# Rescheduling of the last merged-transpose splits, the first output block's joins and the residual reload in the output-projection stage

A Trainium2 kernel in raw Bass, reviewed for correctness before it was run.

## The reference

~~~python
import jax, jax.numpy as jnp
from jax import lax
import numpy as np
D_MODEL = 2048
BATCH = 1
SEQ = 256
DEPTH = 1
HEAD_DIM = 128
N_SB_HEADS = 8
N_DSA_HEADS = 8
N_IDX_HEADS = 16
IDX_DIM = 64
ROPE_THETA = 500000.0
ROPE_DIM = HEAD_DIM // 4
IDX_ROPE_DIM = IDX_DIM // 4
MAX_TOPK = 256
D_FF = 5632
CONV_WIDTH = 3
Q_BLOCK = 128
EPS = 1e-6
SB_W = N_SB_HEADS * HEAD_DIM
DSA_W = N_DSA_HEADS * HEAD_DIM
IDX_QW = N_IDX_HEADS * IDX_DIM
IN_SPLITS = (SB_W, SB_W, SB_W, DSA_W, DSA_W, DSA_W, IDX_QW, IDX_DIM, N_IDX_HEADS, D_MODEL, D_MODEL)
IN_COLS = sum(IN_SPLITS)
IN_OFFSETS = tuple(int(v) for v in np.cumsum(IN_SPLITS)[:-1])
kernel_name = "hybrid_stickbreak_dsa_convffn"
def rms_norm(x, g):
    xf = x.astype(jnp.float32)
    y = xf * lax.rsqrt(jnp.mean(xf * xf, axis=-1, keepdims=True) + EPS)
    return (y * g.astype(jnp.float32)).astype(x.dtype)
def partial_rope(x, positions, rot_dim):
    half = rot_dim // 2
    freqs = ROPE_THETA ** (-jnp.arange(0, rot_dim, 2, dtype=jnp.float32) / rot_dim)
    ang = positions.astype(jnp.float32)[..., None] * freqs
    cos = jnp.cos(ang)[:, :, None, :].astype(x.dtype)
    sin = jnp.sin(ang)[:, :, None, :].astype(x.dtype)
    x1, x2, rest = x[..., :half], x[..., half:rot_dim], x[..., rot_dim:]
    return jnp.concatenate([x1 * cos - x2 * sin, x1 * sin + x2 * cos, rest], axis=-1)
def to_blocks(a):
    b, s = a.shape[:2]
    return a.reshape(b, s // Q_BLOCK, Q_BLOCK, *a.shape[2:]).swapaxes(0, 1)
def from_blocks(a):
    nb, b, qb = a.shape[:3]
    return a.swapaxes(0, 1).reshape(b, nb * qb, *a.shape[3:])
def stick_breaking_attention(q, k, v):
    S = q.shape[1]
    scale = HEAD_DIM ** -0.5
    key_pos = jnp.arange(S)
    starts = jnp.arange(S // Q_BLOCK, dtype=jnp.int32) * Q_BLOCK
    def block(args):
        qb, start = args
        z = jnp.einsum('bqhd,bshd->bhqs', qb, k).astype(jnp.float32) * scale
        t = start + jnp.arange(Q_BLOCK)
        mask = key_pos[None, :] < t[:, None]
        log_beta = jax.nn.log_sigmoid(z)
        log_1mb = jnp.where(mask, jax.nn.log_sigmoid(-z), 0.0)
        suffix = lax.cumsum(log_1mb, axis=3, reverse=True) - log_1mb
        a = jnp.where(mask, jnp.exp(log_beta + suffix), 0.0)
        return jnp.einsum('bhqs,bshd->bqhd', a.astype(v.dtype), v)
    out = lax.map(block, (to_blocks(q), starts))
    return from_blocks(out)
def indexed_sparse_attention(q, k, v, iq, ik, iw, topk):
    B, S = q.shape[:2]
    scale = HEAD_DIM ** -0.5
    idx_scale = IDX_DIM ** -0.5 * N_IDX_HEADS ** -0.5
    key_pos = jnp.arange(S)
    bidx = jnp.arange(B)[:, None, None]
    starts = jnp.arange(S // Q_BLOCK, dtype=jnp.int32) * Q_BLOCK
    def block(args):
        qb, iqb, iwb, start = args
        t = start + jnp.arange(Q_BLOCK)
        sc = jnp.einsum('bqhd,bsd->bqhs', iqb, ik).astype(jnp.float32)
        score = jnp.einsum('bqhs,bqh->bqs', jax.nn.relu(sc), iwb.astype(jnp.float32) * idx_scale)
        causal = key_pos[None, :] <= t[:, None]
        score = jnp.where(causal[None], score, -jnp.inf)
        _, sel = lax.top_k(score, topk)
        valid = sel <= t[None, :, None]
        k_sel = k[bidx, sel]
        v_sel = v[bidx, sel]
        logits = jnp.einsum('bqhd,bqkhd->bhqk', qb, k_sel).astype(jnp.float32) * scale
        logits = jnp.where(valid[:, None], logits, -jnp.inf)
        p = jax.nn.softmax(logits, axis=-1)
        return jnp.einsum('bhqk,bqkhd->bqhd', p.astype(v.dtype), v_sel)
    out = lax.map(block, (to_blocks(q), to_blocks(iq), to_blocks(iw), starts))
    return from_blocks(out)
def causal_depthwise_conv(u, w, b):
    C = u.shape[-1]
    y = lax.conv_general_dilated(u, w[:, None, :].astype(u.dtype), window_strides=(1,),
                                 padding=[(CONV_WIDTH - 1, 0)],
                                 dimension_numbers=('NWC', 'WIO', 'NWC'),
                                 feature_group_count=C)
    return y + b
def setup_inputs(seed: int = 0) -> dict:
    key = jax.random.key(seed)
    ks = jax.random.split(key, 13)
    f32 = jnp.float32
    x = jax.random.normal(ks[0], (BATCH, SEQ, D_MODEL), f32)
    positions = jnp.broadcast_to(jnp.arange(SEQ, dtype=jnp.int32), (BATCH, SEQ))
    attn_norm_g = 1.0 + 0.02 * jax.random.normal(ks[1], (D_MODEL,), f32)
    w_in = jax.random.normal(ks[2], (D_MODEL, IN_COLS), f32) * D_MODEL ** -0.5
    q_norm_g = 1.0 + 0.02 * jax.random.normal(ks[3], (HEAD_DIM,), f32)
    k_norm_g = 1.0 + 0.02 * jax.random.normal(ks[4], (HEAD_DIM,), f32)
    w_branch = jax.random.normal(ks[5], (SB_W + DSA_W, D_MODEL), f32) * SB_W ** -0.5
    w_out = jax.random.normal(ks[6], (D_MODEL, D_MODEL), f32) * D_MODEL ** -0.5
    ffn_norm_g = 1.0 + 0.02 * jax.random.normal(ks[7], (D_MODEL,), f32)
    w_up = jax.random.normal(ks[8], (D_MODEL, 2 * D_FF), f32) * D_MODEL ** -0.5
    conv_w = jax.random.normal(ks[9], (CONV_WIDTH, 2 * D_FF), f32) * CONV_WIDTH ** -0.5
    conv_b = 0.01 * jax.random.normal(ks[10], (2 * D_FF,), f32)
    w_down = jax.random.normal(ks[11], (D_FF, D_MODEL), f32) * D_FF ** -0.5
    return {"x": x, "positions": positions, "attn_norm_g": attn_norm_g, "w_in": w_in,
            "q_norm_g": q_norm_g, "k_norm_g": k_norm_g, "w_branch": w_branch, "w_out": w_out,
            "ffn_norm_g": ffn_norm_g, "w_up": w_up, "conv_w": conv_w, "conv_b": conv_b,
            "w_down": w_down}
def reference(x, positions, attn_norm_g, w_in, q_norm_g, k_norm_g, w_branch, w_out,
              ffn_norm_g, w_up, conv_w, conv_b, w_down):
    B, S, _ = x.shape
    topk = min(MAX_TOPK, S // 4)
    for _layer in range(DEPTH):
        h = rms_norm(x, attn_norm_g)
        proj = h @ w_in
        (q_sb, k_sb, v_sb, q_ds, k_ds, v_ds, q_ix, k_ix, w_ix, g_sb, g_ds) = jnp.split(proj, IN_OFFSETS, axis=-1)
        heads = lambda a, n, d: a.reshape(B, S, n, d)
        o_sb = stick_breaking_attention(heads(q_sb, N_SB_HEADS, HEAD_DIM),
                                        heads(k_sb, N_SB_HEADS, HEAD_DIM),
                                        heads(v_sb, N_SB_HEADS, HEAD_DIM)).reshape(B, S, SB_W)
        qd = partial_rope(rms_norm(heads(q_ds, N_DSA_HEADS, HEAD_DIM), q_norm_g), positions, ROPE_DIM)
        kd = partial_rope(rms_norm(heads(k_ds, N_DSA_HEADS, HEAD_DIM), k_norm_g), positions, ROPE_DIM)
        vd = heads(v_ds, N_DSA_HEADS, HEAD_DIM)
        iq = partial_rope(heads(q_ix, N_IDX_HEADS, IDX_DIM), positions, IDX_ROPE_DIM)
        ik = partial_rope(k_ix[:, :, None, :], positions, IDX_ROPE_DIM)[:, :, 0, :]
        o_ds = indexed_sparse_attention(qd, kd, vd, iq, ik, w_ix, topk).reshape(B, S, DSA_W)
        merged = (jax.nn.sigmoid(g_sb) * (o_sb @ w_branch[:SB_W])
                  + jax.nn.sigmoid(g_ds) * (o_ds @ w_branch[SB_W:]))
        x = x + merged @ w_out
        h = rms_norm(x, ffn_norm_g)
        u = causal_depthwise_conv(h @ w_up, conv_w, conv_b)
        gate, val = jnp.split(u, 2, axis=-1)
        x = x + (jax.nn.silu(gate) * val) @ w_down
    return x
_drawn_inputs = setup_inputs
def setup_inputs(seed=0):
    import zlib
    import numpy as np
    out = dict(_drawn_inputs(seed))
    spreads = {}
    factors = {'attn_norm_g': 3.152, 'q_norm_g': 8.0, 'k_norm_g': 8.0, 'ffn_norm_g': 3.947, 'conv_b': 8.0}
    for name, (base, spread) in spreads.items():
        noise = np.random.default_rng([zlib.crc32(name.encode()), seed]).standard_normal(out[name].shape)
        drawn = base * np.exp(spread * noise) if base else spread * noise
        out[name] = __import__('jax').numpy.asarray(drawn.astype(out[name].dtype))
    for name, factor in factors.items():
        out[name] = (out[name] * factor).astype(out[name].dtype)
    return out
~~~

## The kernel before

This version passed the check below.

Parts that the change does not touch are left out, as marked.

~~~python
import math
from collections import namedtuple
import numpy as np
import concourse.bass as bass
from concourse import mybir
from contextlib import ExitStack
def hybrid_layer(nc, x, positions, attn_norm_g, w_in, q_norm_g, k_norm_g, w_branch, w_out,
                 ffn_norm_g, w_up, conv_w, conv_b, w_down, out):
    f32 = mybir.dt.float32
    f32r = mybir.dt.float32r
    i32 = mybir.dt.int32
    ACT = mybir.ActivationFunctionType
    ALU = mybir.AluOpType
    AX = mybir.AxisListType
    ds = bass.ds
    P = 128
    S, D = x.shape[1], x.shape[2]
    TH = S // P
    KT = D // P
    HD = 128
    NH = 8
    NI, ID = 16, 64
    FF = w_down.shape[0]
    FT = FF // P
    TOPK = min(256, S // 4)
    EPS = 1e-6
    SCALE = HD ** -0.5
    IDX_SCALE = ID ** -0.5 * NI ** -0.5
    HALF = HD // 4 // 2
    IHALF = ID // 4 // 2
    GRP = 512
    CK = 2
    CPG = KT // CK
    BLOCK = 2 * GRP
    SLOTS = 4
    AHEAD = 3
    NB = 5
    TAIL_AT = 7 * BLOCK
    TAIL = ID + NI
    TAIL_CK = 4
    GATE_AT = TAIL_AT + TAIL
    KEYS = P + S
    C_ROWS = KT // TAIL_CK
    Step = namedtuple("Step", "m pair made chunk raw")
    S_BLOCKS = range(2, NB)
    S_PAIRS = KT // 2 // 2
    ROWS_AT = [C_ROWS, C_ROWS + 2 * CPG]
    for b in S_BLOCKS:
        ROWS_AT.append(ROWS_AT[-1] + 2 * CPG + (2 * S_PAIRS if b > 2 else 0))
    C_HEADS = ROWS_AT[-1] + 2 * CPG + 2 * S_PAIRS
    ROWS_AT.append(C_HEADS)
    C_GATES = C_HEADS + 4 * CPG
    C_BRANCH = C_GATES + 8 * CPG
    C_OUT = C_BRANCH + 4 * CPG
    OUT_SUMMED = 3
    OUT_AT = [C_OUT + (2 * CPG + 2 * OUT_SUMMED) * m for m in range(3)]
    C_UP = OUT_AT[2]
    OUT_BLOCKS = range(NB, NB + 2)
    BLOCK_END = {**{b: ROWS_AT[b + 1] for b in S_BLOCKS}, NB: OUT_AT[1], NB + 1: OUT_AT[2]}
# ... lines 60 to 71 left out
    ROW_ORDER = turns(0, 4, 1, 5, 2, 6, 3, 7)
    OUT_ORDER = [[("plain", 4)] + turns(0, 5, 1, 6, 2, 3) + [("plain", 7)],
                 turns(0, 4, 1, 5, 2, 6) + [("plain", 3), ("plain", 7)]]
    ROW_STEPS = block_steps({b: ROW_ORDER for b in S_BLOCKS}, ROWS_AT[2], 0)
    ROW_RAWS = 2 * len(ROW_STEPS)
    OUT_STEPS = block_steps({b: OUT_ORDER[b - NB] for b in OUT_BLOCKS}, C_OUT, ROW_RAWS)
    OUT_RAWS = 2 * len(OUT_STEPS)
    PART = {s.chunk + k: (s, k) for s in ROW_STEPS + OUT_STEPS
            for k in range(2 if s.made is None else 4)}
    ROW_S = [s for s in ROW_STEPS + OUT_STEPS if s.made is not None]
    OUT_FIRST = OUT_STEPS[1]
    FAR_LAST = {b: [s for s in ROW_S if s.m == b][-1].chunk for b in BLOCK_END}
    ROW_LOADS = ROW_RAWS // (SLOTS + 2)
    ROW_SAVED = (C_HEADS - ROWS_AT[2]) // SLOTS - ROW_LOADS
    OUT_EXTRA = (OUT_RAWS - 2 * SLOTS) // (SLOTS + 2)
    OUT_SAVED = (C_UP - C_OUT) // SLOTS - OUT_EXTRA - 2
    ROW_SLOT = [(q + SLOTS) % (SLOTS + 2) for q in range(ROW_RAWS)]
# ... lines 89 to 94 left out
    ROW_TURN = [first_turn(q)
                + ROW_SLOT[ROW_RAWS if q >= ROW_RAWS else 0:q + 1].count(ROW_SLOT[q])
                for q in range(ROW_RAWS + OUT_RAWS)]
    ROW_BEFORE = [max([o for o in range(ROW_RAWS if q >= ROW_RAWS else 0, q)
                       if ROW_SLOT[o] == ROW_SLOT[q]], default=None)
                  for q in range(ROW_RAWS + OUT_RAWS)]
    INDEX_AT = (-3, 1, 5, 9)
    ROW_JOINS = 8 * len(S_BLOCKS)
    S_COPIES = 4 * len(BLOCK_END)
    S_BATCHES = 2 * S_PAIRS // 2
    NU = FF // GRP
    C_DOWN = C_UP + NU * 2 * CPG
    PAIRS = FT // 2
    Batch = namedtuple("Batch", "pair count whole_at diff_at rest_at hi_at lo_at")
    BATCHES = [Batch(8, 2, (1, 1), (2, 0), (2, 1), (3, 1), (4, 0)),
# ... lines 110 to 113 left out
    SUMMED = [b.pair + j for b in BATCHES for j in range(b.count)]
# ... lines 115 to 130 left out
    STEPS, C_END = down_steps()
    WIDE_FROM = 20
    RAW_SLOT = [q % SLOTS if q < WIDE_FROM else (q - WIDE_FROM) % (SLOTS + 2)
                for q in range(2 * len(STEPS))]
    RAW_TURN = [(C_DOWN // SLOTS - ROW_SAVED - OUT_SAVED if RAW_SLOT[q] < SLOTS
                 else ROW_LOADS + OUT_EXTRA) + RAW_SLOT[:q + 1].count(RAW_SLOT[q])
                for q in range(2 * len(STEPS))]
    RAW_BEFORE = [max([o for o in range(q) if RAW_SLOT[o] == RAW_SLOT[q]], default=None)
                  for q in range(2 * len(STEPS))]
    S_LIST = [s for s in STEPS if s.made is not None]
    S_COUNT = {s: i for i, s in enumerate(S_LIST)}
    S_LAST = [[s for s in S_LIST if s.m == m][-1] for m in range(2)]
    P_END = [STEPS[PAIRS].chunk, C_END]
    ORDER = [["11p1", "12v5", "22v5", "u2", "u3", "11p2", "12v3", "21q4", "22e8", "12u2", "21u3",
# ... lines 145 to 151 left out
    NONCAUSAL, TAKEN, MASKED = -1e38, -3e38, -1e30
    ROUND = 1.5 * 2.0 ** 23
    TWO_PI_A, TWO_PI_B = 6.28125, 0.00193500518798828125
    TWO_PI_C = 2 * math.pi - TWO_PI_A - TWO_PI_B
    SIN_MAX = 3.1415925
    FREQS = [float(np.float32(500000.0) ** np.float32(-i / HALF)) for i in range(HALF)]
    ctx = ExitStack()
    with ctx:
        KB = 1024
        ARENA = 206 * KB
        arena = ctx.enter_context(nc.sbuf_tensor("arena", [P, ARENA // 4], f32))
# ... lines 163 to 166 left out
        def sem(name):
            return ctx.enter_context(nc.semaphore(name))
# ... lines 169 to 243 left out
        FAR_AT = {2: (86, 193, 195, 197), 3: (86, 193, 195, 197), 4: (88, 90, 92, 94),
# ... lines 245 to 286 left out
        banks = [ctx.enter_context(nc.psum_tensor(f"bank{i}", [P, 512], f32)) for i in range(8)]
        A, B = banks[:4], banks[4:]
        DIRECT, PARTIAL = (A, B), (B, A)
        NEAR = {2: B, 3: A, 4: B, 5: A, 6: B}
        FAR = {2: A, 3: B, 4: A, 5: B, 6: A}
        FAR_ORDER = (0, 1, 3, 2)
# ... lines 293 to 454 left out
        def _(sp):
# ... lines 456 to 472 left out
            for b in range(2):
                for g in range(2):
                    load_group(ROWS_AT[b] + g * CPG, w_in, 0,
                               2 * BLOCK + (NB - 1 - b) * BLOCK + g * GRP)
            def load_step(step, w, col):
                for k in range(2):
                    q = step.raw + k
                    slot, old = ROW_SLOT[q], ROW_BEFORE[q]
                    if old is not None:
                        was = (ROW_STEPS + OUT_STEPS)[old // 2]
                        wait_alone(sp, lo_done, was.chunk + old % 2 + 1)
                        if was.made is not None:
                            wait_alone(sp, (sum13_done, sum4_done)[old % 2],
                                       ROW_S.index(was) + 1)
                    elif slot < SLOTS:
                        wait_alone(sp, lo_done, (ROWS_AT[2], C_OUT)[stage(step)] - SLOTS + slot + 1)
# ... lines 489 to 493 left out
            for step in ROW_STEPS:
                load_step(step, w_in, (2 + NB - 1 - step.m) * BLOCK)
            with sp.Fori(0, 4) as g:
                load_group(C_HEADS, w_in, CPG * g, GRP * g)
# ... lines 498 to 501 left out
            for step in OUT_STEPS:
                load_step(step, w_out, (step.m - NB) * BLOCK)
            with sp.Fori(0, NU) as n:
                for b in range(2):
                    load_group(C_UP + b * CPG, w_up, 2 * CPG * n, b * FF + GRP * n)
            for i, step in enumerate(STEPS):
                for k in range(2):
                    q = step.raw + k
# ... lines 510 to 534 left out
        def _(act):
# ... lines 536 to 593 left out
            def chunk_hi(c):
# ... lines 595 to 602 left out
                elif k == 2:
                    src = ssum13[stage(step)]
                    act.wait_ge(sum13_done, ROW_S.index(step) + 1)
                else:
                    src = ssum24[stage(step)]
                    act.wait_ge(sum2_done, ROW_S.index(step) + 1)
                    act.wait_ge(sum4_done, ROW_S.index(step) + 1)
                width = GRP if step.made is not None and k == 0 else 2 * GRP
                act.wait_ge(w_used, c - SLOTS + 1)
# ... lines 612 to 643 left out
            def index_block(i):
                for p, first in enumerate(INDEX_AT):
                    if i == first + 1:
                        act.wait_ge(iqT_full, 1 + p + 1)
# ... lines 648 to 662 left out
            def group_out(b, g):
                for t in range(TH):
                    wait_full(act, tok_full, 2 * b + g, TH, t, ROWS_AT[b] + CPG * (g + 1))
                    act.activation(tok[:, NB - 1 - b, t, g * GRP:(g + 1) * GRP],
                                   A[2 * g + t][:, :], ACT.Copy,
                                   scale=rstd2[:, t:t + 1]).then_inc(tok_done, 1)
            def far_copy(b, i):
                act.activation(far_out[b][i][:, :], FAR[b][i][:, :], ACT.Copy).then_inc(far_copied, 1)
            def near_copy(b, o):
                t, h = o // 2, o % 2
                wait_full(act, down_full, b - 2, 4, o, BLOCK_END[b])
                if b == NB:
                    act.activation(near_out[o][:, :], NEAR[b][o][:, :], ACT.Copy)\
                        .then_inc(near_copied, 1)
                    return
                act.activation(tok[:, NB - 1 - b, t, h * GRP:(h + 1) * GRP], NEAR[b][o][:, :],
                               ACT.Copy, scale=rstd2[:, t:t + 1]).then_inc(tok_done, 1)
            def block_out(c):
                for b, end in BLOCK_END.items():
                    last = FAR_LAST[b]
                    if c == last + 4:
                        act.wait_ge(w_used, last + 1)
                        if b > 2:
                            act.wait_ge(row_joined, 8 * (b - 2))
                        far_copy(b, 0)
                    if c == last + 6:
# ... lines 689 to 691 left out
                    if c == last + 7:
                        act.wait_ge(w_used, last + 4)
                        far_copy(b, 2)
                    if c == end + 2 and b != NB + 1:
                        near_copy(b, 0)
                        near_copy(b, 1)
                    if c == (end + 3 if b != NB - 1 else end + 2) and b != NB + 1:
                        near_copy(b, 2)
                        near_copy(b, 3)
# ... lines 701 to 713 left out
            def heads_body(qk, half):
# ... lines 715 to 726 left out
                for r in range(2):
                    act.wait_ge(qn_T, 2 * i + r + 1)
                    act.activation(qkT[:, ds(NH + 2 * i, 2), r * S:(r + 1) * S],
                                   B[r][:, :].rearrange("p (h s) -> p h s", h=2),
                                   ACT.Copy).then_inc(qkT_done, 1)
            act.wait_ge(row_joined, 8 * 2)
            with act.Fori(0, 2) as qk:
                with act.Fori(0, 2) as half:
                    heads_body(qk, half)
            def gates_body(h):
                for j in range(CPG):
# ... lines 738 to 747 left out
                    if j == 2:
                        act.wait_ge(ntop_done, h + 1)
                        for t, (k0, k1) in enumerate(((0, P), (P, KEYS))):
                            act.activation(prob[:, k0:k1], logit[:, k0:k1], ACT.Exp,
                                           bias=ntop[:, t:t + 1], scale=SCALE,
# ... lines 753 to 773 left out
            with act.Fori(0, NH) as h:
                gates_body(h)
            def merged_hi(n, ct):
                act.wait_ge(mix_done, 4 * n + ct + 1)
                act.activation(mT[:, ds(4 * n + ct, 1), 0:S], br[0][ct][:, :].unsqueeze(1),
                               ACT.Copy).then_inc(mT_hi, 1)
            def branch_body(n, before):
                for j in range(CPG):
                    chunk_hi(C_BRANCH + AHEAD + CPG * n + j)
                    if before and j < 4:
                        merged_hi(n - 1, j)
                    if j in (4, 5):
                        for ct in (2 * j - 8, 2 * j - 7):
                            column_halves(col_full, part_done, A, part, 12 + n,
                                          C_BRANCH + CPG // 2 + CPG * n, [ct])
                    if j in (5, 6):
                        for ct in (2 * j - 10, 2 * j - 9):
                            act.activation(sig[0][ct][:, :].unsqueeze(1),
                                           gates[:, ds(4 * n + ct, 1), :],
                                           ACT.Sigmoid).then_inc(sig_done, 1)
                    if j in (6, 7):
                        for ct in (2 * j - 12, 2 * j - 11):
                            act.activation(sig[1][ct][:, :].unsqueeze(1),
                                           gates[:, ds(KT + 4 * n + ct, 1), :],
                                           ACT.Sigmoid).then_inc(sig_done, 1)
                    if n in (2, 3) and j == 0:
                        left_hi_part(n)
                column_halves(bcol_full, bpart_done, B, partb, n, C_BRANCH + CPG + CPG * n)
            act.wait_ge(col_scaled, 12)
            branch_body(0, False)
            for n in range(1, 4):
                branch_body(n, True)
            def square(n):
                m, h, t = n // 4, n // 2 % 2, n % 2
                act.wait_ge(row_joined, ROW_JOINS + 12 * (m + 1))
                act.wait_ge(ss_done, 2 * TH + n - 1)
                act.activation(junk2[:, t, :], y[:, t, ds(GRP * (2 * m + h), GRP)], ACT.Square,
                               accum_out=ss[:, t, 2 * m + h:2 * m + h + 1]).then_inc(ss_done, 1)
            for c in range(C_OUT + AHEAD, C_UP + AHEAD):
                i = c - AHEAD - C_OUT
                chunk_hi(c)
                if 3 <= i < 7:
                    merged_hi(3, i - 3)
                block_out(c)
                if 18 <= c - OUT_AT[1] < 22:
                    square(c - OUT_AT[1] - 18)
                if c == C_UP + 1:
                    transposed_hi(h2T, KT, 1, range(4), A)
            def gate_half(n, ct):
                wait_full(act, col_full, 16 + n, 4, ct, C_UP + CPG + 2 * CPG * n)
                act.activation(u[0][ct][:, 2:S + 2], A[ct][:, S:2 * S], ACT.Copy)\
                    .then_inc(part_done, 1)
            def val_half(n, ct):
                wait_full(act, bcol_full, 4 + n, 4, ct, C_UP + 2 * CPG + 2 * CPG * n)
                act.activation(u[1][ct][:, 2:S + 2], B[ct][:, S:2 * S], ACT.Copy)\
                    .then_inc(bpart_done, 1)
            def gate_silu(n, ct):
                e = 4 * n + ct
                act.wait_ge(gate_w0, e + 1)
                act.activation(silu[ct][:, :], conv[0][ct % 2][:, :], ACT.Silu,
                               bias=params[:, ds(2 * KT + 3 * 2 * FT + e, 1)])\
                    .then_inc(silu_done, 1)
            def ff_hi(n, ct):
                e = 4 * n + ct
                act.wait_ge(act_done, e + 1)
                act.activation(ffT[:, ds(e, 1), 0:S], conv[1][ct % 2][:, :].unsqueeze(1),
                               ACT.Copy).then_inc(ffT_hi, 1)
            def up_step(n, j):
                if j < 4:
                    val_half(n - 1, j)
                at_ = (3, 5, 7, 9) if n is not NU else (3, 5, 7, 10)
                if j in at_:
                    ff_hi(n - 1, at_.index(j))
            def gate_step(n, j):
                if j < 4:
                    gate_half(n, j)
# ... lines 850 to 882 left out
            def between(i, k):
                for b, batch in enumerate(BATCHES):
                    if batch.hi_at == (i, k):
                        left_hi_part(b, batch.pair)
# ... lines 887 to 907 left out
            def copy_p1(m):
# ... lines 909 to 911 left out
                act.activation(u2_sum[:, :], PARTIAL[m][0][:, :], ACT.Copy).then_inc(far_copied, 1)
            for i, step in enumerate(STEPS):
                if step.made is None:
                    down_plain(i, step)
# ... lines 916 to 920 left out
        def _(dve):
# ... lines 922 to 1018 left out
            def weight_sums(c):
                for n, step in enumerate(ROW_S):
                    first_at = step.chunk - (1 if stage(step) else 2)
                    second_at = step.chunk - (0 if step is OUT_FIRST else 1)
# ... lines 1023 to 1108 left out
            def index_block(i):
                for p, first in enumerate(INDEX_AT):
                    if i == first + 1:
                        dve.wait_ge(iqT_hi, p + 1)
# ... lines 1113 to 1128 left out
            def join(b, i):
                n = b - 2
                one_, five, two, three = far_out[b]
                def into_tok(o, term):
                    t, h = o // 2, o % 2
                    cols = tok[:, NB - 1 - b, t, h * GRP:(h + 1) * GRP]
                    dve.wait_ge(tok_done, 2 + 4 * b + o + 1)
                    dve.scalar_tensor_tensor(cols, term[:, :], rstd2[:, t:t + 1], cols,
                                             ALU.mult, ALU.add).then_inc(row_joined, 1)
                if i == 0:
                    dve.wait_ge(far_copied, 4 * n + 4)
                    dve.tensor_tensor(two[:, :], two[:, :], one_[:, :], ALU.add)\
                        .then_inc(row_joined, 1)
                if i == 1:
                    dve.wait_ge(row_joined, 8 * n + 1)
                    dve.tensor_tensor(three[:, :], three[:, :], two[:, :], ALU.add)\
                        .then_inc(row_joined, 1)
                if i == 2:
                    dve.wait_ge(row_joined, 8 * n + 2)
                    dve.tensor_tensor(two[:, :], five[:, :], two[:, :], ALU.subtract)\
                        .then_inc(row_joined, 1)
                if i == 3:
                    dve.wait_ge(row_joined, 8 * n + 3)
                    dve.tensor_tensor(five[:, :], five[:, :], three[:, :], ALU.subtract)\
                        .then_inc(row_joined, 1)
                if i == 4:
                    into_tok(0, one_)
                if i == 5:
                    into_tok(1, two)
                if i == 6:
                    dve.wait_ge(row_joined, 8 * n + 4)
                    into_tok(2, three)
                if i == 7:
                    into_tok(3, five)
            def joins(c):
                for b in S_BLOCKS:
                    at_ = c - ROWS_AT[b + 1]
                    if b == NB - 1 and at_ == 2:
                        join(b, 0)
                        join(b, 1)
                    if b < NB - 1 and 0 < at_ < 24 and at_ % 6 == 2:
                        join(b, at_ // 6 * 2)
                        join(b, at_ // 6 * 2 + 1)
# ... lines 1172 to 1191 left out
            ROUNDS = TOPK // 8 // 4
# ... lines 1193 to 1200 left out
            def heads_body(qk, half):
                i = 2 * qk + half
                for j in range(CPG):
# ... lines 1204 to 1222 left out
                    if i and j in (0, 2):
                        join(NB - 1, 2 * i + j // 2)
                    if j == 3 or i and j == 5:
                        take(i, j // 4)
# ... lines 1227 to 1272 left out
            with dve.Fori(0, NH) as h:
                gates_body(h)
            def merged_lo(n, ct):
                dve.wait_ge(mT_hi, 4 * n + ct + 1)
                dve.tensor_tensor(mT[:, ds(4 * n + ct, 1), S:2 * S],
# ... lines 1278 to 1280 left out
            def branch_body(n, before):
                for j in range(CPG):
                    c = C_BRANCH + AHEAD + CPG * n + j
                    chunk_lo(c)
                    if before and j < 4:
                        merged_lo(n - 1, j)
                    if before and j == 4:
                        dve.wait_ge(mT_done, 4 * n)
# ... lines 1289 to 1302 left out
            def out_add(m, o, term):
                t, h = o // 2, o % 2
                cols = y[:, t, (2 * m + h) * GRP:(2 * m + h + 1) * GRP]
                dve.tensor_tensor(cols, cols, term, ALU.add).then_inc(row_joined, 1)
            def out_sums(m, n):
                one_, five, two, three = far_out[NB + m]
                before = ROW_JOINS + 12 * m
                if n == 0:
                    dve.wait_ge(far_copied, 4 * (3 + m) + 4)
                    dve.tensor_tensor(two[:, :], two[:, :], one_[:, :], ALU.add)\
                        .then_inc(row_joined, 1)
                    dve.wait_ge(row_joined, before + 1)
                    dve.tensor_tensor(three[:, :], three[:, :], two[:, :], ALU.add)\
                        .then_inc(row_joined, 1)
                if n == 1:
                    dve.wait_ge(x_again, 16 * 4 * (m + 1))
                    dve.wait_ge(row_joined, before + 2)
                    out_add(m, 0, one_[:, :])
                    out_add(m, 2, three[:, :])
                if n == 2:
                    dve.tensor_tensor(two[:, :], five[:, :], two[:, :], ALU.subtract)\
                        .then_inc(row_joined, 1)
                    dve.tensor_tensor(five[:, :], five[:, :], three[:, :], ALU.subtract)\
                        .then_inc(row_joined, 1)
                if n == 3:
                    dve.wait_ge(row_joined, before + 6)
                    out_add(m, 1, two[:, :])
                    out_add(m, 3, five[:, :])
            def out_near(o):
                dve.wait_ge(near_copied, o + 1)
                dve.wait_ge(row_joined, ROW_JOINS + 8)
                out_add(0, o, near_out[o][:, :])
            for c in range(C_OUT + AHEAD, C_UP + AHEAD):
                i = c - AHEAD - C_OUT
                chunk_lo(c)
                if 3 <= i < 7:
                    merged_lo(3, i - 3)
                if i == 7:
                    for b in range(2):
                        for k in range(4):
                            dve.memset(u[b][k][:, 0:2], 0.0).then_inc(pad_zero, 1)
                weight_sums(c)
                for m in range(2):
                    if 0 <= c - FAR_LAST[NB + m] - 7 < 4:
                        out_sums(m, c - FAR_LAST[NB + m] - 7)
                if c - OUT_AT[1] in (16, 17):
                    for o in ((0, 1), (2, 3))[c - OUT_AT[1] - 16]:
                        out_near(o)
                if c == C_UP + 1:
                    transposed_lo(h2T, KT, 1, range(4), A)
                if c == C_UP + 2:
                    dve.wait_ge(row_joined, ROW_JOINS + 20)
                    for o in range(4):
                        wait_full(dve, down_full, 4, 4, o, C_UP)
                        out_add(1, o, NEAR[NB + 1][o][:, :])
            dve.wait_ge(pad_zero, 8)
            def u_sum(b, n, ct):
                ready, full_at, done = ((part_done, 64, col_done), (bpart_done, 16, bcol_done))[b]
                dve.wait_ge(ready, full_at + 4 * n + ct + 1)
                dve.tensor_tensor(u[b][ct][:, 2:S + 2], (A, B)[b][ct][:, 0:S],
                                  u[b][ct][:, 2:S + 2], ALU.add).then_inc(done, 1)
            def neighbours(b, n, ct):
                e = 4 * n + ct
                w2, w1, w0 = ((gate_w2, gate_w1, gate_w0), (val_w2, val_w1, val_w0))[b]
                for k, before, done in ((1, w2, w1), (0, w1, w0)):
                    column = 2 * KT + 2 * FT * k + b * FT
                    dve.wait_ge(before, e + 1)
                    dve.scalar_tensor_tensor(conv[b][ct % 2][:, :], u[b][ct][:, k:k + S],
                                             params[:, ds(column + e, 1)], conv[b][ct % 2][:, :],
                                             ALU.mult, ALU.add).then_inc(done, 1)
            def ff_lo(n, ct):
                e = 4 * n + ct
                dve.wait_ge(ffT_hi, e + 1)
                dve.tensor_tensor(ffT[:, ds(e, 1), S:2 * S], conv[1][ct % 2][:, :].unsqueeze(1),
                                  ffT[:, ds(e, 1), 0:S].bitcast(f32), ALU.subtract)\
                    .then_inc(ffT_done, 1)
            def up_step(n, j):
                if j < 4:
                    u_sum(1, n - 1, j)
                at_ = (4, 6, 8, 10) if n is not NU else (4, 6, 8, 11)
                if j in at_:
                    ff_lo(n - 1, at_.index(j))
                at_ = (1, 3, 5, 7) if n is not NU else (1, 3, 5, 8)
                if j in at_:
                    neighbours(1, n - 1, at_.index(j))
            def gate_step(n, j):
                if j < 4:
# ... lines 1390 to 1469 left out
            def between(i, k):
                for b, batch in enumerate(BATCHES):
                    if batch.whole_at == (i, k):
                        left_whole(b, batch.pair)
# ... lines 1474 to 1525 left out
            def down_summed(i, step):
# ... lines 1527 to 1530 left out
                down_lo(step.chunk + 3, sum24)
            for i, step in enumerate(STEPS):
                if step.made is None:
                    after = STEPS[i + 1] if i + 1 < len(STEPS) else None
# ... lines 1535 to 1558 left out
        def _(pool):
# ... lines 1560 to 1580 left out
            pool.dma_start(qk_gain[:, 1, :], k_norm_g.partition_broadcast(P))\
                .then_inc(gain_in, 16)
            for i, f in enumerate(FREQS):
                pool.memset(freq[:, i:i + 1], f).then_inc(freq_set, 1)
            pool.memset(one[:, :], 1.0).then_inc(scale_set, 1)
# ... lines 1586 to 1605 left out
            rotate(k_ix[:, :, :, 0:2 * IHALF],
                   lambda a, b: tail[:, :, a:b].unsqueeze(2).to_broadcast([P, TH, 2, b - a]),
                   rot_k, cos_i, sin_i, 2, IHALF, kix_b, 3, kix_done)
            for b in range(1, NB):
                q4 = tok[:, NB - 1, :, ds(4 * ID * (b - 1), 4 * ID)]\
                    .rearrange("p t (h d) -> p t h d", h=4)
                pool.wait_ge(tok_done, 2 + (2 if b < 3 else 4))
# ... lines 1613 to 1655 left out
            def head_body(h, more):
# ... lines 1657 to 1663 left out
                wait_alone(pool, pinv_done, h + 1)
                for t, (k0, k1) in enumerate(((0, P), (P, KEYS))):
                    pool.tensor_scalar(prob[:, k0:k1], prob[:, k0:k1], pinv[:, t:t + 1], None,
                                       ALU.mult).then_inc(prob_done, 1)
                if more:
                    pool.wait_ge(logit_full, h + 1)
                    stage_sb(h + 1)
                wait_alone(pool, stick_raw, h + 1)
                pool.affine_select(out=diagonal(stick), in_=diagonal(stick), compare_op=ALU.is_gt,
                                   fill=0.0, base=0, pattern=[[0, 2], [1, P]],
                                   channel_multiplier=-1).then_inc(stick_done, 1)
                if more:
                    stage_ds(h + 1)
            pool.wait_ge(col_scaled, 4)
            pool.wait_ge(qkT_done, 8)
            with pool.Fori(0, NH - 1) as h:
                head_body(h, True)
            head_body(NH - 1, False)
            def mix_body(n):
                for ct in range(4):
                    pool.wait_ge(sig_done, 8 * n + ct + 1)
                    pool.wait_ge(col_done, 48 + 4 * n + ct + 1)
                    pool.tensor_tensor(br[0][ct][:, :], br[0][ct][:, :], sig[0][ct][:, :],
                                       ALU.mult).then_inc(mix_a, 1)
                for ct in range(4):
                    pool.wait_ge(sig_done, 8 * n + 4 + ct + 1)
                    pool.wait_ge(bcol_done, 4 * n + ct + 1)
                    pool.tensor_tensor(br[1][ct][:, :], br[1][ct][:, :], sig[1][ct][:, :],
                                       ALU.mult).then_inc(mix_b, 1)
                    pool.wait_ge(mix_a, 4 * n + ct + 1)
                    pool.wait_ge(mix_b, 4 * n + ct + 1)
                    pool.tensor_tensor(br[0][ct][:, :], br[0][ct][:, :], br[1][ct][:, :],
                                       ALU.add).then_inc(mix_done, 1)
            with pool.Fori(0, 4) as n:
                mix_body(n)
            for m, used in enumerate((C_OUT + 4, OUT_AT[1] + 2)):
                for t in range(TH):
                    for h in range(2):
                        cols = slice(m * BLOCK + h * GRP, m * BLOCK + (h + 1) * GRP)
                        pool.wait_ge(w_used, used + 3 * (2 * t + h))
                        pool.dma_start(y[:, t, cols], x[0, t * P:(t + 1) * P, cols])\
                            .then_inc(x_again, 16)
            def column(first, e):
                return params[:, ds(first + e, 1)].to_broadcast([P, S])
            CONV_B = 2 * KT + 3 * 2 * FT
            def begin(b, n, ct, ready, at_, done):
                e = 4 * n + ct
                if not isinstance(e, int) or e >= 2:
                    pool.wait_ge((silu_done, ffT_done)[b], e - 1)
                pool.wait_ge(ready, at_ + e + 1)
                pool.tensor_tensor(u[b][ct][:, 2:S + 2], u[b][ct][:, 2:S + 2], rms_row[:, :],
                                   ALU.mult).then_inc((gate_scaled, val_scaled)[b], 1)
                pool.wait_ge((gate_scaled, val_scaled)[b], e + 1)
                pool.tensor_tensor(conv[b][ct % 2][:, :], u[b][ct][:, 2:S + 2],
                                   column(2 * KT + 2 * FT * 2 + b * FT, e), ALU.mult)\
                    .then_inc(done, 1)
            def gate_tiles(n):
                for ct in range(4):
                    begin(0, n, ct, col_done, 64, gate_w2)
            def val_tiles(n):
                for ct in range(4):
                    e = 4 * n + ct
                    c = conv[1][ct % 2][:, :]
                    begin(1, n, ct, bcol_done, 16, val_w2)
                    pool.wait_ge(val_w0, e + 1)
                    pool.tensor_tensor(c, c, column(CONV_B + FT, e), ALU.add)\
                        .then_inc(val_bias, 1)
                    pool.wait_ge(val_bias, e + 1)
                    pool.wait_ge(silu_done, e + 1)
                    pool.tensor_tensor(c, c, silu[ct][:, :], ALU.mult).then_inc(act_done, 1)
# ... lines 1734 to 1742 left out
        def _(pe):
            def mm(o, l, r, start, stop):
                return pe.matmul(o, l, r, start=start, stop=stop, skip_group_check=True)
            def rows_chunk(c, slot, src, kts, width, outs, first, last, free, full):
# ... lines 1747 to 1749 left out
                pe.wait_ge(lo_done, c)
                for o, (bank, t, c0, c1) in enumerate(outs):
                    if first and free is not None:
                        free(o)
                    out_ = bank[:, 0:c1 - c0]
                    for j, kt in enumerate(kts):
                        xh = src[:, kt, t * P:(t + 1) * P]
                        xl = src[:, kt, S + t * P:S + (t + 1) * P]
# ... lines 1758 to 1763 left out
            def cols_chunk(c, slot, src, kts, bank, first, last, free, full):
# ... lines 1765 to 1767 left out
                for ct in range(4):
                    if first and free is not None:
                        free(ct)
                    cs = slice(ct * P, (ct + 1) * P)
                    for j, kt in enumerate(kts):
                        if not (first and j == 0):
                            mm(bank[ct][:, 0:S], wl[:, j, cs], src[:, kt, 0:S], False, False)
# ... lines 1775 to 1848 left out
            def after_index(i):
                for p, first in enumerate(INDEX_AT):
                    if i == first:
                        pe.wait_ge(iq_done, 3 * (p + 1))
# ... lines 1853 to 1888 left out
            def row_product(b, bank, c, half, xh, xl, last=False):
                o = banks.index(bank)
                first = (b, o) not in begun
                begun.add((b, o))
                if first and b == 2:
                    if o < 4:
                        pe.wait_ge(tok_done, 2 + 4 + o + 1)
                    else:
                        pe.wait_ge(relu_done, 1 + NI)
                elif first and b == NB:
                    if o < 4:
                        pe.wait_ge(col_done, 60 + o + 1)
                    else:
                        pe.wait_ge(bcol_done, 12 + o - 4 + 1)
                elif first and (o < 4) == (FAR[b - 1] is A):
                    pe.wait_ge(far_copied, 4 * (b - 3) + FAR_ORDER.index(o % 4) + 1)
                elif first and b < NB:
                    pe.wait_ge(tok_done, 2 + 4 * (b - 1) + o % 4 + 1)
                elif first:
# ... lines 1908 to 1916 left out
            def rows_plain(step, last):
                for k in range(2):
# ... lines 1919 to 1930 left out
                    if step is OUT_STEPS[-2] and k == 1:
                        pe.wait_ge(far_copied, S_COPIES)
                        pe.wait_ge(row_joined, ROW_JOINS + 12)
                        transposes(1, range(4), y, A)
            def rows_summed(step, end):
# ... lines 1936 to 1952 left out
            for step in ROW_STEPS:
                if step.made is None:
                    rows_plain(step, step.pair == KT // 2 - 1)
                else:
                    rows_summed(step, step.chunk == FAR_LAST[step.m])
            def heads_body(i):
                def free(ct):
                    pe.wait_ge(col_done, 4 * i - 4 + ct + 1)
                first_group = isinstance(i, int)
                def free0(ct):
                    pe.wait_ge(far_copied, 4 * (len(S_BLOCKS) - 1) + FAR_ORDER.index(ct) + 1)
                for j in range(CPG):
                    cols_chunk(C_HEADS + CPG * i + j + 1, j % SLOTS, hT,
                               range(CK * j, CK * (j + 1)), A, j == 0, j == CPG - 1,
                               free0 if first_group else free, col_full)
                    if j == 7:
                        if first_group:
                            pe.wait_ge(tok_done, 2 + 4 * NB)
                        pe.wait_ge(qn_done, i + 1)
                        pe.wait_ge(qkT_done, 2 * i)
# ... lines 1973 to 2040 left out
            for step in OUT_STEPS:
                if step.made is None:
                    rows_plain(step, step.pair == KT // 2 - 1)
                else:
                    rows_summed(step, step.chunk == FAR_LAST[step.m])
            def up_body(n):
                first_pair = isinstance(n, int)
# ... lines 2048 to 2057 left out
                for b in range(2):
                    for j in range(CPG):
# ... lines 2060 to 2065 left out
                        if first_pair and b == 0 and j < 6:
                            pe.wait_ge(row_joined, ROW_JOINS + (22 if j == 0 else 24))
                            transposes(1, [4 + 2 * j, 5 + 2 * j], y)
                        if first_pair and b == 0 and j == 6:
# ... lines 2070 to 2131 left out
_INS = ["x", "positions", "attn_norm_g", "w_in", "q_norm_g", "k_norm_g", "w_branch", "w_out",
        "ffn_norm_g", "w_up", "conv_w", "conv_b", "w_down"]
def kernel(**inputs):
# ... lines 2135 to 2138 left out
    for name in _INS:
        a = np.ascontiguousarray(inputs[name])
        arrays[f"in_{name}"] = a
        args.append(nc.dram_tensor(f"in_{name}", a.shape, mybir.dt.from_np(a.dtype),
                                   kind="ExternalInput").ap())
    shape = inputs["x"].shape
    out = nc.dram_tensor("out", shape, mybir.dt.float32, kind="ExternalOutput").ap()
# ... lines 2146 to 2149 left out
~~~

## The change

The output stage crowds ScalarE and VectorE work into a few chunks: the last four hi/lo splits of `mT` and the pad memsets into its first chunks, and the Strassen-style joins of the first output block into four consecutive ones. The change moves the splits to chunks just ahead of the products that read them, and moves the pad memsets behind the splits. It also spreads the first block's four join steps over chunks with less VectorE work. Because the join that waits on `x_again` now runs later, the reload of the second half of `x` gets an explicit wait on `row_joined`.

~~~diff
--- before.py
+++ after.py
@@ -811,10 +811,10 @@
                                accum_out=ss[:, t, 2 * m + h:2 * m + h + 1]).then_inc(ss_done, 1)
             for c in range(C_OUT + AHEAD, C_UP + AHEAD):
                 i = c - AHEAD - C_OUT
                 chunk_hi(c)
-                if 3 <= i < 7:
-                    merged_hi(3, i - 3)
+                if i in (7, 8, 11, 12):
+                    merged_hi(3, (7, 8, 11, 12).index(i))
                 block_out(c)
                 if 18 <= c - OUT_AT[1] < 22:
                     square(c - OUT_AT[1] - 18)
                 if c == C_UP + 1:
@@ -1334,18 +1334,18 @@
                 out_add(0, o, near_out[o][:, :])
             for c in range(C_OUT + AHEAD, C_UP + AHEAD):
                 i = c - AHEAD - C_OUT
                 chunk_lo(c)
-                if 3 <= i < 7:
-                    merged_lo(3, i - 3)
-                if i == 7:
+                if i in (8, 9, 12, 13):
+                    merged_lo(3, (8, 9, 12, 13).index(i))
+                if i == 14:
                     for b in range(2):
                         for k in range(4):
                             dve.memset(u[b][k][:, 0:2], 0.0).then_inc(pad_zero, 1)
                 weight_sums(c)
-                for m in range(2):
-                    if 0 <= c - FAR_LAST[NB + m] - 7 < 4:
-                        out_sums(m, c - FAR_LAST[NB + m] - 7)
+                for m, joins_at in enumerate(((7, 10, 16, 22), (7, 8, 9, 10))):
+                    if c - FAR_LAST[NB + m] in joins_at:
+                        out_sums(m, joins_at.index(c - FAR_LAST[NB + m]))
                 if c - OUT_AT[1] in (16, 17):
                     for o in ((0, 1), (2, 3))[c - OUT_AT[1] - 16]:
                         out_near(o)
                 if c == C_UP + 1:
@@ -1696,8 +1696,10 @@
                                        ALU.add).then_inc(mix_done, 1)
             with pool.Fori(0, 4) as n:
                 mix_body(n)
             for m, used in enumerate((C_OUT + 4, OUT_AT[1] + 2)):
+                if m:
+                    pool.wait_ge(row_joined, ROW_JOINS + 3)
                 for t in range(TH):
                     for h in range(2):
                         cols = slice(m * BLOCK + h * GRP, m * BLOCK + (h + 1) * GRP)
                         pool.wait_ge(w_used, used + 3 * (2 * t + h))
~~~

## The check

The check is the build for the chip, then a run in the instruction-level simulator with its race detector on. The run must end, and the outputs must be finite and agree with the reference within bounds. The ways it can end:

A. it passes
B. a data race: two accesses to the same memory (SBUF, PSUM or DRAM) that nothing orders, a PSUM bank conflict among them
C. a semaphore race: a wait that different increments can meet, or an increment or clear that is not ordered with a wait and can change what the wait sees
D. deadlock or hang: instructions wait on each other for ever, whether the build finds the cycle, the simulator stops, or the run times out
E. NaN or inf turns up in an output or on the way
F. wrong values: finite, but they differ from the reference by more than the check allows
G. a read of memory that was never written or still holds another tile's data, or an access out of bounds
H. the build refuses the kernel: no space, an operand or instruction that the hardware rules do not allow, or a check of the builder such as low-precision accumulation
I. the chip stops the program with an error

## The review, before the run

**Numbers.** `C_OUT`=236, `OUT_AT`=[236, 258, 280], `C_UP`=280, `ROW_JOINS`=24. Block 5 runs plain 4 at 236, summed 0 at 238, plain 5 at 242, summed 1 at 244, plain 6 at 248, summed 2 at 250, plain 3 at 254 and plain 7 at 256. This gives `FAR_LAST[5]`=250 and `FAR_LAST[6]`=270. The edited loops start at c=239.

**Splits of `mT` 12..15.** ACT now runs `merged_hi(3, ·)` at c=246, 247, 250, 251. DVE runs `merged_lo` at 247, 248, 251, 252, each behind `dve.wait_ge(mT_hi, 4 * n + ct + 1)`. Each hi comes earlier in ACT's stream than the chunk DVE needs, so the two engines cannot block each other.

PE reads kt 12 and 13 at chunks 248 and 249, and kt 14 and 15 at 256 and 257. A wait per kt, or per pair (`mT_done` ≥ 14), is met in time.

A wait for all 16 at chunk 248 would deadlock. The last lo follows `chunk_lo(252)`, and `chunk_hi(252)` waits `w_used` ≥ 249, meaning chunk 248 is finished. The PE wait is in omitted lines. The deadlines fit a per-kt wait, but this place deserves the least trust.

**Lifetime of `br[0]`.** Its last read moves from c=245 to c=252.
- The pad memset moves to i=14 (c=253), behind the last `merged_lo`. It therefore stays behind Pool's mix as well, through `mix_done` and `mT_hi`.
- `far_copy(5, 0)` at c=254 proves only that `w_used` ≥ 251, so DVE has passed `chunk_lo(250)`. If `far_out[5]` overlaid `br[0]`, this would be a new race.
- The pads of `u` must survive from the memset onward. If `u` is what overlays `br`, no far tile can lie there. The arena map is not shown.

**First-block joins.** `(7, 10, 16, 22)` gives c=257, 260, 266, 272.
- `row_joined` goes to 26, 28, 30, 32. The waits `before + 2` and `before + 6` are 26 and 30, as before, so same-engine dependences stay guarded.
- `out_near` at 274 and 275 waits for 32 and takes the count to 36.
- The second block still starts at 277 with `before`=36 and ends its eight increments at 44, which matches `ROW_JOINS + 20`.

**Reuse of far tiles.** `far_copy(6, 0)` at ACT c=274 waits `row_joined` ≥ 8·4=32, which is the end of the step at DVE c=272. DVE needs only chunks ACT has already split, so there is no cycle. `near_out` is written at c=260 and 261. That was already unordered against the old last join at c=260, so it must be disjoint from `far_out[5]`. The second-block columns of `y` would clash only if a far tile were laid inside `y`, which is unlikely.

**`x_again`.** Previously the wait for 64 came at c=258, and the second-block loads needed `w_used` ≥ 260, so it was ordered. Now the wait comes at c=260, and `w_used` ≥ 260 proves only `chunk_lo(259)`. Alone, this would let later loads meet the wait for 64. The Trainium skill's "DMA: Bandwidth & Descriptors" page warns about transfers sharing a semaphore in this way.

The new `pool.wait_ge(row_joined, ROW_JOINS + 3)` closes it. Count 27 is raised by `out_add(0, 0)`, which DVE issues after its `x_again` wait.

Pool has finished `mix_body`, and nobody needs its next loads before c=278, so the new wait closes no cycle.

**Consumers further on.** PE's transposes and ACT's `square` wait for `ROW_JOINS + 12`, reached at c=275 as before. `pad_zero` still totals 8.

**PSUM, shapes, numerics.** Banks and operands are untouched. The additions into `y` keep their order, so the values should be identical.

The open doubts are the hidden PE wait on `mT_done` and the hidden arena map. Every count that can be worked out agrees.

Chances: A 74%, B 10%, C 3%, D 9%, E 1%, F 1%, G 1%, H 1%, I 0%.

Forecast: A.

## The result

The version passed the check. It also gave the right result on a Trainium2 chip.

## An earlier try

An earlier version of this change failed with a semaphore race:

~~~text
SemaphoreRace: Pool (I-5967) increments semaphore 117:x_again from 64 to 80 and is not ordered after DVE (I-4614)'s wait for it >= 64, which can be met by Pool (I-5959) (incremented it to 16), Pool (I-5961) (incremented it to 32), Pool (I-5963) (incremented it to 48), Pool (I-5965) (incremented it to 64) and also by Pool (I-5961) (incremented it to 32), Pool (I-5963) (incremented it to 48), Pool (I-5965) (incremented it to 64) and this update: on hardware the wait may pass after either.
~~~

From that version to this one:

~~~diff
--- before.py
+++ after.py
@@ -1691,18 +1691,20 @@
                     pool.tensor_tensor(br[1][ct][:, :], br[1][ct][:, :], sig[1][ct][:, :],
                                        ALU.mult).then_inc(mix_b, 1)
                     pool.wait_ge(mix_a, 4 * n + ct + 1)
                     pool.wait_ge(mix_b, 4 * n + ct + 1)
                     pool.tensor_tensor(br[0][ct][:, :], br[0][ct][:, :], br[1][ct][:, :],
                                        ALU.add).then_inc(mix_done, 1)
             with pool.Fori(0, 4) as n:
                 mix_body(n)
             for m, used in enumerate((C_OUT + 4, OUT_AT[1] + 2)):
+                if m:
+                    pool.wait_ge(row_joined, ROW_JOINS + 3)
                 for t in range(TH):
                     for h in range(2):
                         cols = slice(m * BLOCK + h * GRP, m * BLOCK + (h + 1) * GRP)
                         pool.wait_ge(w_used, used + 3 * (2 * t + h))
                         pool.dma_start(y[:, t, cols], x[0, t * P:(t + 1) * P, cols])\
                             .then_inc(x_again, 16)
             def column(first, e):
                 return params[:, ds(first + e, 1)].to_broadcast([P, S])
             CONV_B = 2 * KT + 3 * 2 * FT
~~~

## Which parts matter

Each of these was run through the same check:

- the change without its part at lines 815 to 816 (from `if 3 <= i < 7:`) of the kernel before: passed the check
- the change without its part at lines 1338 to 1340 (from `if 3 <= i < 7:`) of the kernel before: deadlocked ("DeadlockException: Deadlock detected! / simulate(): machine quiescent with 8 timeline(s) still parked — deadlock: /   core 0 I-2395: parked on SemWait { wait: SyncWait { sync_type: semaphore, id: 237, ant_name: Some("sum13_done"), wait_mode: sem_ge_imm, wait_value: Some(14), wait_reg: None }, receive_overhead_ns: 4 }")
- the change without its part at lines 1700 to 1700 (from `for t in range(TH):`) of the kernel before: failed with a semaphore race ("SemaphoreRace: Pool (I-5967) increments semaphore 117:x_again from 64 to 80 and is not ordered after DVE (I-4614)'s wait for it >= 64, which can be met by Pool (I-5959) (incremented it to 16), Pool (I-5961) (incremented it to 32), Pool (I-5963) (incremented it to 48), Pool (I-5965) (incremented it to 64) and also by Pool (I-5961) (incremented it to 32), Pool (I-5963) (incremented it to 48), Pool (I-5965) (incremented it to 64) and this update: on hardware the wait may pass after either.")

## Why

**Residual reload and `x_again`.** `out_sums(0, 1)` waits `dve.wait_ge(x_again, 16 * 4 * (m + 1))`, that is 64, the total of the first four loads. While those four loads may still be in flight, the fifth load must not add to the semaphore until that wait has passed.

In the kernel before, the wait stood at DVE c=258. The fifth load waits `w_used` ≥ 260, so chunk 259 is finished. PE waits `pe.wait_ge(lo_done, c)` before a chunk in the printed `rows_chunk`; if the unprinted lines of the output steps do the same, DVE had passed `chunk_lo(259)` and the wait before it.

The new offsets `(7, 10, 16, 22)` put the wait at c=260, after `chunk_lo(260)`. `w_used` ≥ 260 no longer proves it. The earlier try failed there: Pool's update "from 64 to 80" is "not ordered after" DVE's wait. The sixth load waits for 263, which implies `chunk_lo(262)`, so the gap is one load wide.

`pool.wait_ge(row_joined, ROW_JOINS + 3)` closes it. The count starts at 24. `out_sums(0, 0)` raises it to 26, and 27 comes from `out_add(0, 0)`, issued after the `x_again` wait. Requiring only 26 would prove just the joins before that wait and leave the race (not run). The run without the Pool lines gave the same race message.

**The two halves of the `mT` splits.** ACT issues `merged_hi(3, 0)` at c=246, after `chunk_hi(246)`. Chunk 246 is part k=2 of the second summed step of block 5, so `chunk_hi(246)` waits `sum13_done` ≥ 14.

On DVE, the sums for that step come from `weight_sums` at about c=243; the lines that raise `sum13_done` are not printed. With DVE's old schedule, `merged_lo(3, 0)` stands at c=242, ahead of `weight_sums` in that body. It waits `mT_hi` ≥ 13, which only `merged_hi(3, 0)` raises.

So ACT waits for a DVE instruction placed behind `merged_lo(3, 0)`, and DVE waits for an ACT instruction placed behind `chunk_hi(246)`. The run without the DVE part deadlocked with a wait on `sum13_done` for 14. The message names no engine, and SP has a wait of the same form, so that the parked one is ACT's is an inference.

In the final version `merged_lo(3, 0)` is at c=247, past those sums. The run with ACT's splits left early passed: early hi halves only wait longer for their readers.

**PE's need for `mT`.** The last lo half follows `chunk_lo(252)`, and `chunk_hi(252)` needs `w_used` ≥ 249. A PE wait for all sixteen tiles before chunk 248 would close a cycle. The pass rules that out; the exact wait is not printed.

**Later joins.** Counts 25 to 32 are reached at c=257, 260, 266 and 272. ACT's `far_copy(6, 0)` at c=274 waits for 32, and DVE's last join follows `chunk_lo(272)`, for a chunk which ACT has already split. `out_near` at c=274 also waits for 32. An offset of 25 instead of 22 would put the join at c=275, behind DVE's own wait in `out_near`: a deadlock by count (not run).

**Pads.** The memsets of `u` moved to c=253, behind the last `merged_lo`. If `u` overlays `br`, memsets left at c=246 would precede reads of `br[0]`. Neither the overlay nor such a version is shown. The run without the DVE part left both the lo splits and the memsets in their old places, so it does not test this.

## On a chip

The version also gave the right result on a Trainium2 chip. One good run does not itself prove the order: the Trainium skill's "DMA: Bandwidth & Descriptors" page reports that a later transfer's early completions can fill a shared semaphore's count, and the new `row_joined` wait in the code is what excludes that here.

## The review in hindsight

The forecast, A, was right. The deciding step was the `x_again` paragraph. It found that "`w_used` ≥ 260 proves only `chunk_lo(259)`" once the wait stands at c=260, and that count 27 "is raised by `out_add(0, 0)`, which DVE issues after its `x_again` wait". The earlier try and the run without the Pool lines confirm the first, and the pass agrees with the second.

One imprecision: "this would let later loads meet the wait for 64" is too wide. `used + 3 * (2 * t + h)` makes the next load wait for 263, which already orders it, so only the first load of the second half was open.

The line "Each hi comes earlier in ACT's stream than the chunk DVE needs" is the condition that the left-out DVE part violates. The review did not name `sum13_done` as the other side of that cycle, but in the version under review those sums stand before `merged_lo(3, 0)` in DVE's stream, so that cycle is not there. Its least-trusted place, the unprinted PE wait on `mT_done`, turned out compatible with the schedule.

## What to carry to other kernels

When a semaphore wait moves later in one engine's stream, recompute what its indirect ordering still proves: a two-chunk shift here let the next DMA's increment meet a wait meant for the four before it. The fix here was a wait on a count that is raised only after the moved wait; check the exact value, and that the new wait closes no cycle. When a producer and its consumer on two engines are rescheduled, move them with regard to what each engine issues next: delaying only the producer deadlocked, while delaying only the consumer passed.
